# A change to a kernel

A Trainium2 kernel in Tile. Each change is traced through the code before it is run; then its result is given, and at the end why.

## The inputs

From the reference program:

~~~python
D_MODEL = 1024
BATCH = 1
SEQ = 512
DEPTH = 2
CTX_LEN = 256
GRID_W = 64
BLOCK_Q = 128
ROPE_THETA = 10000.0
EPS = 1e-6
GROUP_W = D_MODEL // 4
D_MIX = 4 * GROUP_W
POOL_WINDOWS = (2, 4, 8, 16)
POOL_GC = GROUP_W // len(POOL_WINDOWS)
GQA_HEADS = 4
GQA_KV_HEADS = 2
GQA_HD = GROUP_W // GQA_HEADS
HY_ORDER = 2
HY_C = GROUP_W
HY_BANDS = 8
HY_EMB = 1 + 2 * HY_BANDS
HY_FW = 64
HY_DIRS = 2
HY_DECAY_TARGET = 1e-2
HY_FAST_PCT = 0.3
HY_SLOW_PCT = 1.5
MLA_HEADS = 4
MLA_Q_RANK = D_MODEL // 4
MLA_KV_RANK = D_MODEL // 8
MLA_NOPE = GROUP_W // MLA_HEADS
MLA_ROPE = MLA_NOPE // 2
MLA_V = GROUP_W // MLA_HEADS
N_EXPERTS = 16
EC_CAPACITY = 2
EXPERT_FF = D_MODEL // 2
COL_SIZES = (GQA_KV_HEADS * GQA_HD, GQA_KV_HEADS * GQA_HD, MLA_KV_RANK, MLA_ROPE,
             GQA_HEADS * GQA_HD, MLA_Q_RANK, GROUP_W, (HY_ORDER + 1) * HY_C)
COL_SPLITS = tuple(sum(COL_SIZES[:i + 1]) for i in range(len(COL_SIZES) - 1))
IN_COLS = sum(COL_SIZES)
~~~

The reference program's inputs, by name, type and shape:

~~~text
x: float32 [1, 512, 1024]
c: float32 [1, 1024]
ctx: float32 [1, 256, 1024]
c_ctx: float32 [1024]
norm1_g: float32 [2, 1024]
norm2_g: float32 [2, 1024]
w_mod: float32 [2, 1024, 6144]
b_mod: float32 [2, 6144]
w_in: float32 [2, 1024, 1952]
w_out: float32 [2, 1024, 1024]
pool_w: float32 [2, 4, 64, 64]
pool_scale: float32 [2, 256]
gqa_qnorm_g: float32 [2, 64]
gqa_knorm_g: float32 [2, 64]
hy_conv_w: float32 [2, 3, 768]
hy_conv_b: float32 [2, 768]
hy_f_w1: float32 [2, 17, 64]
hy_f_b1: float32 [2, 64]
hy_f_w2: float32 [2, 64, 64]
hy_f_b2: float32 [2, 64]
hy_f_w3: float32 [2, 64, 1024]
hy_freq: float32 [2, 64]
hy_bias: float32 [2, 2, 256]
mla_cq_g: float32 [2, 256]
mla_w_uq: float32 [2, 256, 384]
mla_ckv_g: float32 [2, 128]
mla_w_ukv: float32 [2, 128, 512]
mla_qnorm_g: float32 [2, 96]
mla_knorm_g: float32 [2, 96]
router_w: float32 [2, 1024, 16]
exp_w_gate: float32 [2, 16, 1024, 512]
exp_w_up: float32 [2, 16, 1024, 512]
exp_w_down: float32 [2, 16, 512, 1024]
~~~

## The kernel

This version passes the check below. Parts that the changes do not touch are left out, as marked.

~~~python
import math
from contextlib import ExitStack, contextmanager
from itertools import chain
import numpy as np
import concourse.bass as bass
import concourse.tile as tile
from concourse import mybir
F32 = mybir.dt.float32
F32R = mybir.dt.float32r
U32 = mybir.dt.uint32
AF = mybir.ActivationFunctionType
OP = mybir.AluOpType
AX = mybir.AxisListType
D = 1024
SEQ = 512
CTX = 256
NT = SEQ + CTX
DEPTH = 2
EPS = 1e-6
N_EXP = 16
GRID_W = 64
GROUPS = [[(128, 256), (0, 128)], [(416, 672)], [(256, 416)], [(672, 928)], [(928, 1184)],
          [(1184, 1440)], [(1440, 1696)], [(1696, 1952)]]
GW = [sum(b - a for a, b in g) for g in GROUPS]
PADW = 816
def blocks_(a):
    k, n = a.shape
    return np.ascontiguousarray(a.reshape(k // 128, 128, n).transpose(1, 0, 2).reshape(128, -1)).astype(np.float32)
# ... lines 29 to 37 left out
    def rope(width):
        m = width // 4
        inv = 10000.0 ** (-np.arange(m) / m)
        c, s = np.zeros((SEQ, width)), np.zeros((SEQ, width))
        for h in range(2):
            ang = (pos[h].astype(f32)[:, None] * inv.astype(f32)[None, :]).astype(f32).astype(np.float64)
            o = h * width // 2
            c[:, o:o + m], c[:, o + m:o + 2 * m] = np.cos(ang), np.cos(ang)
            s[:, o:o + m], s[:, o + m:o + 2 * m] = -np.sin(ang), np.sin(ang)
        return [a.reshape(4, 128, width).transpose(1, 0, 2).reshape(128, -1) for a in (c, s)]
# ... lines 48 to 88 left out
SMALL = dict(b_mod=48, norm1_g=8, norm2_g=8, pool_scale=2, conv_w=18, conv_b=6, hy_bias=4, cq_g=2, ckv_g=1)
SMALLW = dict(pool_w=256, w_uq=768, w_ukv=512)
def offsets(d):
    o, r = 0, {}
    for k, n in d.items():
        r[k] = (o, o + n)
        o += n
    return r, o
SO, SN = offsets(SMALL)
WO, WN = offsets(SMALLW)
def layout(a):
# ... lines 100 to 103 left out
    def cols(v):
        return np.asarray(v).reshape(-1, 128).T
# ... lines 106 to 108 left out
    def kblocks(w):
        n = w.shape[-1]
        return np.ascontiguousarray(w.reshape(w.shape[0], 8, 128, n).transpose(0, 2, 1, 3)).reshape(w.shape[0], 128, 8 * n)
# ... lines 112 to 120 left out
    for l in range(2):
# ... lines 122 to 128 left out
        for g in range(4):
            s = (g % 2) * 64
            pw[s:s + 64, g // 2, s:s + 64] = a["pool_w"][l, g]
        router.append(a["router_w"][l].reshape(8, 128, 16).transpose(1, 0, 2).reshape(128, 128))
        smallw.append(np.concatenate([
            pw.reshape(128, 256),
            a["mla_w_uq"][l].reshape(2, 128, 384).transpose(1, 0, 2).reshape(128, 768), a["mla_w_ukv"][l]], axis=1))
        gains.append(np.concatenate([a["gqa_knorm_g"][l], a["gqa_qnorm_g"][l], a["mla_qnorm_g"][l], a["mla_knorm_g"][l]]))
    out["small"] = np.stack(small)
    out["smallw"], out["router"] = np.stack(smallw), np.stack(router)
# ... lines 139 to 148 left out
SLOTS = ([0, 1, 4, 2, 5, 3], 5, 4), ([0, 1, 2, 7, 8, 3, 4, 5, 6], 6, 4)
EARLY = 3, 9
LATE_STEPS = ((1, 0), (1, 2), (2, 0), (2, 2))
SCALE_BY = dict(g="vvpppv", m="vvpvpp")
EVACUATE_BY = dict(g="avaa", m="aaaa")
HYENA_BY = "pvppvvvppp"
class Pipe:
    def __init__(self):
        self.active = []
    def add(self, gen):
        self.active.append(gen)
    def tick(self, n=1):
        for _ in range(n):
            for g in list(self.active):
                if next(g, self) is self:
                    self.active.remove(g)
    def drain(self):
        while self.active:
            self.tick()
class Block:
    RING = 3
    FLIGHT = 3
    def __init__(self, ctx, tc, I, out, dbg=None):
        self.ctx, self.tc, self.nc, self.I, self.out = ctx, tc, tc.nc, I, out
        self.dbg = dbg or {}
        nc = self.nc
        enter = ctx.enter_context
        self.const = enter(tc.tile_pool(name="const", bufs=1))
        self.work = enter(tc.tile_pool(name="work", bufs=2))
        self.ring = enter(tc.tile_pool(name="ring", bufs=self.RING))
        self.ps = enter(tc.tile_pool(name="ps", bufs=1, space=bass.MemoryType.PSUM))
        self.dram = enter(tc.tile_pool(name="dram", bufs=1, space=bass.MemoryType.DRAM))
        self.run()
    def pool(self, name, bufs=1, side=None):
        kw = {"side": side} if side else {}
        return self.tc.tile_pool(name=name, bufs=bufs, reuse_waits="tile", **kw)
    def ps1(self):
        return self.ps.tile([128, 512], F32, name="b1", tag="b1", bufs=4)
    def ps2(self):
        return self.ps.tile([128, 1024], F32, name="b2", tag="b2", bufs=2)
    def dump(self, key, ap, where=None):
        if key in self.dbg:
            o = self.dbg[key]
            self.nc.sync.dma_start(o if where is None else o[where], ap)
    def load(self, src, width=2048, own=None):
        t = self.ring.tile([128, 2048], F32, name="ringt", tag="ringt") if own is None else own
        self.nc.sync.dma_start(t[:, :width], src)
        return t
    @contextmanager
    def in_order(self):
        traced = self.nc.cur_bb.bb.instructions
        n = len(traced)
        yield
        prev = None
        for i in self.nc.cur_bb.bb.instructions[n:]:
            if i.engine == mybir.EngineType.PE:
                if prev:
                    self.tc.add_manual_dep(i, prev, mybir.DependencyInfo(
                        mybir.DependencyClass.NoSync, mybir.DependencyReason.DATA), reason="in order")
                prev = i.name
    def run(self):
        nc, I = self.nc, self.I
        c = self.const
        self.cst = c.tile([128, I["cst"].shape[1]], F32, name="cst")
        nc.sync.dma_start(self.cst, I["cst"])
        self.ident = self.cst[:, 0:128]
        self.sel16 = self.cst[:, 128:144]
# ... lines 216 to 219 left out
        self.ones = c.tile([128, 1], F32, name="ones")
        nc.vector.memset(self.ones, 1.0)
        self.eps = c.tile([128, 1], F32, name="eps")
        nc.vector.memset(self.eps, EPS)
        d = self.dram
        self.xs = [d.tile([n, D], F32, name=f"xs{i}") for i, n in enumerate((SEQ, CTX))]
        self.xh = [d.tile([n, D], F32, name=f"xh{i}") for i, n in enumerate((SEQ, CTX))]
        self.spec = {(l, s): d.tile([2, 128, 2 if s == "l" else 1, 2, 2, 256], F32, name=f"spec{l}{s}")
                     for l in range(2) for s in ("l", "c") if (l, s) != (1, "c")}
        self.sqn = {k: c.tile([128, 4], F32, name=f"sqn{k[0]}{k[1]}") for k in self.spec}
        self.mrow = [d.tile([48, 2, 128], F32, name=f"mrow{l}") for l in range(2)]
        cT = c.tile([128, 8, 2], F32, name="cT")
        nc.sync.dma_start(cT, I["cT"].rearrange("p (k s) -> p k s", s=2))
        tables = self.open_layer(0)
        self.lay0 = self.lay
        self.scT = self.lay.tile([128, 8, 32], F32, name="scT")
        nc.vector.memset(self.scT, 0.0)
        nc.scalar.activation(self.scT[:, :, 0:2], cT, AF.Silu)
        self.small, self.modT = {}, {}
        self.load_small(0)
        npg, self.fcg = self.pool("norm"), self.pool("filtc")
        np_ = npg.__enter__()
        self.fc = self.fcg.__enter__()
        with self.pool("filt", side="right") as p:
            scr = dict(sp=[p.tile([128, 1024], F32, name=f"fsp{i}") for i in range(4)][::-1])
            self.filter_loads(p)
            self.filter_mlp(p, scr["sp"][3][:, :NT])
            p.tile([128, 2048], F32, name="spare")
            for k, w, n in (("od", 512, 2), ("acc", 1024, 1), ("s", 1024, 1)):
                scr[k] = [p.tile([128, w], F32, name=f"f{k}{i}") for i in range(n)]
            self.tabs["l"] = p.tile([128, 2, 2, 2, 256], F32, name="fdftl")
            scr["EO"] = [p.tile([128, 4096], F32, name="fEO")]
            scr["z"] = [self.fws]
            first = []
            for i in range(8):
                own = self.layt[:, 2048 * i - 6144:2048 * i - 4096] if i in (3, 4) else None
                first.append(self.load(I["wmod"][0, i // 2, i % 2], own=own))
                if i == 2:
                    nc.sync.dma_start(self.tabs["l"], I["fdftl"].rearrange("p (x r b f) -> p x r b f", x=2, r=2, b=2))
                if i == 4:
                    rows = self.row_loads(0, np_)
            mod = self.modulation(0, first)
            for _ in range(8):
                next(mod)
            for t, src in tables:
                nc.sync.dma_start(t, src)
            xh = self.norm_rows(np_, rows)
            self.filters(scr, "l")
        self.side = chain(mod, self.modulation(1))
        for l in range(DEPTH):
            npg, xh = self.layer(l, npg, xh) or (None, None)
    def load_small(self, l):
        nc, I, c = self.nc, self.I, self.const
        self.small[l] = c.tile([128, SN], F32, name="small", tag="small", bufs=2)
        nc.gpsimd.dma_start(self.small[l], I["small"][l])
    def open_layer(self, l):
        nc, I = self.nc, self.I
        self.layg = self.pool("lay")
        p = self.lay = self.layg.__enter__()
        n = I["cstl"].shape[1]
        self.layt = p.tile([128, max(n + WN + 320 + 1536, 4096)], F32, name="layt")
        t = self.layt[:, :n]
        tables = [(t, I["cstl"])]
        self.ropeG = [t[:, 256 * i:256 * i + 256].rearrange("p (b d) -> p b d", b=4) for i in range(2)]
        self.ropeM = [t[:, 512 + 128 * i:640 + 128 * i].rearrange("p (b d) -> p b d", b=4) for i in range(2)]
        self.edges = t[:, 768:832].rearrange("p (c e w) -> p c e w", c=2, e=4)
        self.winv = t[:, 832:834]
        self.smw = self.layt[:, n:n + WN]
        tables.append((self.smw, I["smallw"][l]))
        n += WN
        self.gr = self.layt[:, n:n + 320]
        n += 320
        self.tG = self.layt[:, n:n + 1024].rearrange("p (b i r w) -> p b i r w", b=4, i=2, r=2)
        self.tM = self.layt[:, n + 1024:n + 1536].rearrange("p (b i r w) -> p b i r w", b=4, i=2, r=2)
        tables.append((self.gr, I["gains"][l][None, :].to_broadcast([128, 320])))
        self.wr = self.const.tile([128, 128], F32, name="router", tag="router")
        return tables + [(self.wr, I["router"][l])]
    def sm(self, l, k):
        a, b = SO[k]
        return self.small[l][:, a:b]
    def modulation(self, l, first=()):
        nc = self.nc
        if l not in self.small:
            self.load_small(l)
        mod = self.const.tile([128, 96], F32, name="modT", tag="modT", bufs=2)
        self.modT[l] = mod
        bm = self.sm(l, "b_mod")
        for j in range(12):
            pt = self.ps1()
            for kh in range(2):
                w = first.pop(0) if first else self.load(self.I["wmod"][l, j, kh])
                for kk in range(4):
                    nc.tensor.matmul(pt[32 * kk:32 * kk + 32, :], self.scT[:, 4 * kh + kk, :],
                                     w[:, 512 * kk:512 * kk + 512], start=kh == 0, stop=kh == 1,
                                     tile_position=(0, 32 * kk))
            part = self.lay0.tile([128, 512], F32, name="part", tag="part", bufs=1)
            nc.scalar.activation(part, pt, AF.Copy)
            yield
            pm = self.ps1()
            for q in range(4):
                nc.tensor.transpose(pm[:, 128 * q:128 * q + 128], part[:, 128 * q:128 * q + 128], self.ident)
            m = mod[:, 8 * j:8 * j + 8].rearrange("p (q s) -> p q s", s=2)
            nc.vector.tensor_reduce(m, pm.rearrange("p (q k s) -> p q s k", q=4, k=4)[:, :, 0:2], axis=AX.X, op=OP.add)
            nc.vector.tensor_tensor(m, m, bm[:, 4 * j:4 * j + 4][:, :, None].to_broadcast([128, 4, 2]), op=OP.add)
            yield
        pr = self.ps1()
        nc.tensor.transpose(pr[:96, :128], mod, self.ident)
        row = self.lay0.tile([96, 128], F32, name="mrow", tag="mrow", bufs=1)
        nc.vector.tensor_copy(row, pr[:96, :128])
        nc.gpsimd.dma_start(self.mrow[l].rearrange("n s d -> (n s) d"), row)
        self.dump(f"mod{l}", mod)
    def mod_cols(self, l, seg, s):
        return self.modT[l].rearrange("p (g k s) -> p g k s", g=6, s=2)[:, seg, :, s]
    def scale_shift(self, l, which):
        nc = self.nc
        A = self.const.tile([128, 2, 8], F32, name=f"A{which}", tag=f"A{which}", bufs=2)
        B = self.const.tile([128, 2, 8], F32, name=f"B{which}", tag=f"B{which}", bufs=2)
        g = self.sm(l, f"norm{which}_g")
        base = 3 * (which - 1)
        for s in range(2):
            nc.vector.scalar_tensor_tensor(A[:, s], self.mod_cols(l, base + 1, s), 1.0, g, op0=OP.add, op1=OP.mult)
            nc.vector.tensor_copy(B[:, s], self.mod_cols(l, base, s))
        return A, B
    def filter_loads(self, p):
        nc, I = self.nc, self.I
        self.feats = p.tile([17, NT], F32, name="feats")
        nc.scalar.dma_start(self.feats, I["feats"])
        self.fw = p.tile([128, 1283], F32, name="fsm")
# ... lines 348 to 350 left out
        for s, nb, n, b0, p in (("l", 4, SEQ, 0, p), ("c", 2, CTX, 4, self.fc)):
            self.decay[s] = p.tile([128, nb, 256], F32, name="decay" + s)
            nc.scalar.dma_start(self.decay[s], dec[:, b0:b0 + nb])
        t = self.tabs["c"] = self.fc.tile([128, 2, 2, 1, 128], F32, name="fdftc")
        nc.scalar.dma_start(t, I["fdftc"].rearrange("p (x r b f) -> p x r b f", x=2, r=2, b=1))
    def filter_mlp(self, p, k):
        nc, w = self.nc, self.fw
        sc = p.tile([128, 3], F32, name="fsc")
# ... lines 359 to 362 left out
        for st in range(2):
# ... lines 364 to 366 left out
            u = p.tile([128, NT], F32, name="fu", tag="fu")
# ... lines 368 to 370 left out
            h = p.tile([128, NT], F32, name="fh", tag="fh", bufs=2)
            nc.scalar.activation(h, u, AF.Sin, scale=6.283184)
            src, K = h, 128
        t = self.fws = p.tile([128, 512], F32, name="fws")
# ... lines 375 to 378 left out
        H, W = self.fc.tile([128, NT], F32R, name="fhs"), self.fc.tile([128, 1024], F32R, name="fw3")
        Wl = self.fc.tile([64, 1024], F32R, name="fw3l")
# ... lines 381 to 386 left out
        self.hidd = self.dram.tile([64, 1536], F32, name="hidd")
        nc.gpsimd.dma_start(self.hidd[:, 0:512], src[64:128, 0:512])
        nc.gpsimd.dma_start(self.hidd[:, 512:1536], w[64:128, 256:1280])
    def filters(self, scr, s):
        nb, n, o0 = (4, SEQ, 0) if s == "l" else (2, CTX, 512)
        def tile(k):
            if k == "EO":
                return [scr[k][0][:, 1024 * b:1024 * b + 1024] for b in range(nb)]
            t = scr[k].pop(0)
            scr[k].append(t)
            return t[0:1] if k == "z" else t
        for _ in self.filter_spectrum(tile, self.hid[:, o0:o0 + n], self.w3, self.decay[s], self.tabs[s], nb, n,
                                      self.spec[0, s], self.sqn[0, s]):
            pass
# ... lines 401 to 408 left out
        rows = dict(EO=[t[:, 1024 * i:1024 * i + 1024] for t in (e0, e1) for i in range(2)], acc=b[:, :1024],
                    s=b[:, 1024:2048], z=c[0:1, 512:1024])
        turn = dict(od=[b[:, 1024:2048], c[:, 1024:2048]], sp=[a[:, :1024], a[:, 1024:2048], c[:, :1024]])
        def tile(k):
            if k in rows:
                return rows[k]
            t = turn[k].pop(0)
            turn[k].append(t)
            return t
# ... lines 418 to 473 left out
    def layer(self, l, npg, xh):
        nc, I, tc = self.nc, self.I, self.tc
# ... lines 476 to 478 left out
        side = Pipe()
        if not last:
            side.add(self.side)
        otp = [self.pool(f"oT{i}", side="right") for i in range(4)]
        self.oT = [[None] * 8, [None] * 8]
        wid = SEQ if last else NT
        def alloc(i, ks):
            p = otp[i].__enter__()
            for h in range(2):
                t = p.tile([128, len(ks), wid], F32R, name=f"oT{h}")
                for j, k in enumerate(ks):
                    self.oT[h][k] = t[:, j]
        alloc(0, (0, 1))
        gp = otp[1].__enter__()
        self.G = gp.tile([128, 3072], F32, name="rowsG", tag="rowsG").rearrange("p (b w) -> p b w", b=6)
        def mla_out():
            t = gp.tile([128, 3072], F32R, name="oTm", tag="rowsG")
            for j in range(4):
                self.oT[j % 2][6 + j // 2] = t[:, wid * j:wid * j + wid]
        with ExitStack() as rows_stack:
            cvg = self.pool("cv")
            with self.pool("hT", side="right") as hp:
                hT = [hp.tile([128, 8, NT], F32R, name=f"hT{i}") for i in range(2)]
                self.norm1(l, hT, xh, A1, B1)
                if not l:
                    g = self.G.rearrange("p b w -> p (b w)")
                    od = self.fc.tile([128, 512], F32, name="fod")
                    scr = {k: [self.fc.tile([128, w], F32, name="f" + k)] for k, w in (("s", 1024), ("sp", 1024), ("z", 512))}
                    self.filters(dict(scr, od=[od], EO=[g[:, 0:2048]], acc=[g[:, 2048:3072]]), "c")
                    self.fcg.__exit__(None, None, None)
                self.conv_tables(l, last)
                self.gain_tables(l)
                npg.__exit__(None, None, None)
                rows = rows_stack.enter_context(self.pool("rows"))
                self.MQ = rows.tile([128, 6, 384], F32, name="rowsMQ")
                self.MK = rows.tile([128, 6, 384], F32, name="rowsMK")
                self.MV = rows.tile([128, 6, 256], F32, name="rowsMV")
                self.rsq = rows.tile([128, 6, 12], F32, name="rsq")
                self.cv = cvg.__enter__().tile([128, 6, wid], F32, name="cv")
                self.project_in(l, hT, last, side)
            alloc(2, (4, 5))
            alloc(3, (2, 3))
            with self.pool("probs", side="right") as pp:
                ag, hyg, am = self.pool("attG", side="right"), self.pool("hy"), self.pool("attM")
                hy = Pipe()
                for g in self.hyena(l, hyg.__enter__(), last):
                    hy.add(g)
                def hyena_done():
                    hy.drain()
                    for g in (hyg, cvg):
                        g.__exit__(None, None, None)
                    return am.__enter__()
# ... lines 531 to 543 left out
        slots = own + rest if last else rest[:-n4] + own + rest[-n4:]
        rings = dict(ring2=r2p, ringt=self.ring)
        first = {t: r2p.tile([128, 2048], F32, name=t, tag=t) for t in [f"ring2{i}" for i in range(n2)]}
        W, load = self.expert_loads(l, rings, slots, first, n2 if last else self.FLIGHT)
# ... lines 548 to 555 left out
        self.xn = xp.tile([128, nb, D], F32, name="xn")
# ... lines 557 to 566 left out
        for _ in late:
            pass
        for o in [wog] + otp[::-1]:
            o.__exit__(None, None, None)
        r3g, xgg, mg, r4g = [self.pool(n, side="right") for n in ("ring3", "xg", "moe", "ring4")]
        r3, xgp = r3g.__enter__(), xgg.__enter__()
        mp = mg.__enter__()
        xg0 = None
        if not last:
            xg0 = xgp.tile([128, 8, 128], F32, name="xg0", tag="xg0", bufs=2)
            self.gather_rows(self.slot_matrix(rp, sel[0], 0), A2, B2, xg0)
        rpg.__exit__(None, None, None)
        xpg.__exit__(None, None, None)
        rings["ring3"], rings["ring4"] = r3, r4g.__enter__()
        rwg = self.pool("raw", side="right")
        if not last:
            self.rawp = rwg.__enter__()
        self.moe(l, mp, xgp, sel, xg0, A2, B2, last, W, load, len(slots) - early)
        for o in (rkg, r2g, r4g, mg, xgg) if last else (r2g, rwg, r4g, mg, xgg):
            o.__exit__(None, None, None)
        nxt = None
        if not last:
            tables = self.open_layer(l + 1)
            npg = self.pool("norm")
            np_ = npg.__enter__()
            rows = self.row_loads(l + 1, np_)
            for t, src in tables:
                nc.sync.dma_start(t, src)
            nxt = npg, self.norm_rows(np_, rows)
        r3g.__exit__(None, None, None)
        return nxt
    def xsrc(self, l):
        return [self.I["xin"][0:SEQ], self.I["xin"][SEQ:NT]] if l == 0 else self.xs
    def gain_tables(self, l):
        nc, gr = self.nc, self.gr
        for tab, rp, go, w in ((self.tG, self.ropeG, (0, 64), 64), (self.tM, self.ropeM, (128 + 64, 224 + 64), 32)):
            m = w // 4
            for i in range(2):
                g = gr[:, go[i]:go[i] + w]
                nc.gpsimd.tensor_tensor(tab[:, :, i, 0, :], rp[0], g[:, None, :].to_broadcast([128, 4, w]), op=OP.mult)
                for h in range(2):
                    for x in range(2):
                        o, q = 2 * m * h + m * x, 2 * m * h + m * (1 - x)
                        nc.gpsimd.tensor_tensor(tab[:, :, i, 1, o:o + m], rp[1][:, :, o:o + m],
                                                g[:, q:q + m][:, None, :].to_broadcast([128, 4, m]), op=OP.mult)
    def conv_tables(self, l, last):
        nc, c = self.nc, self.lay
        self.cw, self.cb, self.hb = {}, {}, {}
        for s in ("l",) if last else ("l", "c"):
            q = self.sqn[l, s]
            rs = c.tile([128, 4], F32, name="rsn" + s)
            nc.vector.reciprocal(rs, q)
            w = c.tile([128, 3, 6], F32, name="cw" + s)
            b = c.tile([128, 6], F32, name="cb" + s)
            h = c.tile([128, 2, 2], F32, name="hb" + s)
# ... lines 622 to 629 left out
    def split(self, hi, lo, src, eng="act"):
        nc = self.nc
        if eng == "act":
            nc.scalar.activation(hi, src, AF.Copy)
        else:
            nc.vector.tensor_copy(hi, src)
        nc.vector.tensor_tensor(lo, src, hi.bitcast(F32), op=OP.subtract)
    def rstd(self, out, ss, n):
        nc = self.nc
        nc.scalar.activation(out, ss, AF.Sqrt, bias=self.eps, scale=1.0 / n)
        nc.vector.reciprocal(out, out)
    def row_loads(self, l, p):
        rows = []
        for s, nb in ((0, 4), (1, 2)):
            for b in range(nb):
                x = p.tile([128, D], F32, name="xrow", tag="xrow", bufs=6)
                self.nc.sync.dma_start(x, self.xsrc(l)[s][128 * b:128 * b + 128])
                rows.append(x)
        return rows
    def norm_rows(self, p, rows):
        nc, out = self.nc, []
        for s, nb in ((0, 4), (1, 2)):
            for b in range(nb):
                x = rows.pop(0)
                j = p.tile([128, D], F32, name="junk", tag="junk", bufs=1)
                ss = self.work.tile([128, 1], F32, name="ss", tag="ss", bufs=4)
                nc.scalar.activation(j, x, AF.Square, accum_out=ss)
                r = self.work.tile([128, 1], F32, name="rs", tag="rs", bufs=4)
                self.rstd(r, ss, D)
                d = p.tile([128, 128], F32, name="diag", tag="diag", bufs=6)
                nc.vector.tensor_scalar(d, self.ident, r, None, op0=OP.mult)
                out.append((x, d))
        self.npool = p
        return out
    def norm1(self, l, hT, xh, A1, B1):
        nc, p = self.nc, self.npool
        for s, b0, nb in ((0, 0, 4), (1, 4, 2)):
            o = 128 * b0
            w = 128 * nb
            for k in range(8):
                pt = self.ps1()
                for i in range(nb):
                    x, d = xh[b0 + i]
                    nc.tensor.matmul(pt[:, 128 * i:128 * i + 128], x[:, 128 * k:128 * k + 128], d, start=True, stop=True)
                a, b = A1[:, s, k:k + 1], B1[:, s, k:k + 1]
                hi, lo = hT[0][:, k, o:o + w], hT[1][:, k, o:o + w]
                nc.scalar.activation(hi, pt[:, :w], AF.Identity, bias=b, scale=a)
                t = p.tile([128, 512], F32, name="h32", tag="h32", bufs=3)[:, :w]
                if k % 2:
                    nc.vector.tensor_scalar(t, pt[:, :w], a, b, op0=OP.mult, op1=OP.add)
                    nc.gpsimd.tensor_tensor(lo, t, hi.bitcast(F32), op=OP.subtract)
                else:
                    nc.vector.tensor_scalar(t, hi.bitcast(F32), b, None, op0=OP.subtract)
                    nc.vector.scalar_tensor_tensor(lo, pt[:, :w], a, t, op0=OP.mult, op1=OP.subtract)
    def project_in(self, l, hT, last, side):
        nc = self.nc
        wpg, rpg, plg = [self.pool(n, side="right") for n in ("win", "rtmp", "pl")]
        upg = self.pool("up")
        wp, rp = wpg.__enter__(), rpg.__enter__()
        def split_group(g):
            w = self.load(self.I[f"win{g}"][l], 8 * GW[g])
            n = GW[g]
            hi, lo = [], []
            for k in range(8):
                a = wp.tile([128, 256], F32R, name="whi", tag="whi", bufs=8)
                b = wp.tile([128, 256], F32R, name="wlo", tag="wlo", bufs=8)
                self.split(a[:, :n], b[:, :n], w[:, n * k:n * k + n])
                hi.append(a[:, :n])
                lo.append(b[:, :n])
            return hi, lo
        def tok_major(hi, lo, b, n):
            pt = self.ps1()
            t = slice(128 * b, 128 * b + 128)
            for k in range(8):
                nc.tensor.matmul(pt[:, :n], hT[0][:, k, t], hi[k], start=k == 0, stop=False)
                nc.tensor.matmul(pt[:, :n], hT[0][:, k, t], lo[k], start=False, stop=False)
                nc.tensor.matmul(pt[:, :n], hT[1][:, k, t], hi[k], start=False, stop=k == 7)
            return pt
        def col_major(hi, lo, c, ctx):
            pt = self.ps2()
            cs = slice(128 * c, 128 * c + 128)
            for k in range(8):
                for w, h, first, end in ((hi, 0, True, False), (lo, 0, False, False), (hi, 1, False, True)):
                    for a, b in ((0, 512), (512, 768)) if ctx else ((0, 512),):
                        nc.tensor.matmul(pt[:, a:b], w[k][:, cs], hT[h][:, k, a:b],
                                         start=first and k == 0, stop=end and k == 7)
            return pt
# ... lines 717 to 721 left out
        for x, g in enumerate(order):
            hi, lo = w.pop(g)
            todo = qblocks if g == 3 else blocks
            for b in todo:
# ... lines 726 to 730 left out
                else:
                    pt = tok_major(hi, lo, b, n)
                    if g == 2 or g == 3:
                        raw = rp.tile([128, 256], F32, name="raw", tag="raw", bufs=3)
# ... lines 735 to 746 left out
        up = self.up = upg.__enter__().tile([128, 2, PADW], F32, name="up")
# ... lines 748 to 773 left out
    def rope_add(self, p, dst, src, tab, b, heads, m, tag):
        nc = self.nc
        w = 4 * m
        C = tab[0][:, None, :].to_broadcast([128, heads, w])
        t = p.tile([128, heads, w], F32, name="rt" + tag, tag="rt" + tag, bufs=2)
# ... lines 779 to 787 left out
    def gqa_rows(self, l, p, b, has_q):
# ... lines 789 to 791 left out
        X = self.G[:, b, 128:512].rearrange("p (h d) -> p h d", d=64)
        sq = p.tile([128, 6, 64], F32, name="sqg", tag="sqg", bufs=1)
# ... lines 794 to 800 left out
        for i, (h0, h1) in enumerate(((0, 2), (2, 6))):
            if i and not has_q:
                continue
            Y = X[:, h0:h1]
# ... lines 805 to 809 left out
    def low_rank(self, l, p, raw, parts, gain, n):
        nc = self.nc
        st = self.work.tile([128, 2], F32, name="mst", tag="mst", bufs=4)
        jk = p.tile([128, 256], F32, name="mjk", tag="mjk", bufs=1)
# ... lines 814 to 816 left out
        rr = self.work.tile([128, 1], F32, name="mrr", tag="mrr", bufs=4)
        self.rstd(rr, st[:, 0:1], n)
        yield
        pt = self.ps1()
# ... lines 821 to 823 left out
        xT = p.tile([128, 2, 128], F32, name="mxT", tag="mxT", bufs=2)
# ... lines 825 to 828 left out
    def mla_k_rows(self, l, p, b, raw):
# ... lines 830 to 834 left out
        K = self.MK[:, b].rearrange("p (h d) -> p h d", h=4)
# ... lines 836 to 838 left out
        sq = p.tile([128, 4, 96], F32, name="sqm", tag="sqm", bufs=1)
        nc.scalar.activation(sq[:, :, 0:64], K[:, :, 0:64], AF.Square)
        rk = self.work.tile([128, 4], F32, name="mrk", tag="mrk", bufs=2)
# ... lines 842 to 847 left out
        kr = p.tile([128, 1, 32], F32, name="mkr", tag="mkr", bufs=2)
# ... lines 849 to 855 left out
    def mla_q_rows(self, l, p, b, raw):
# ... lines 857 to 862 left out
        Q = self.MQ[:, b].rearrange("p (h d) -> p h d", h=4)
        nc.scalar.activation(self.MQ[:, b], pq[:, :384], AF.Copy, scale=rr)
        sq = p.tile([128, 4, 96], F32, name="sqm", tag="sqm", bufs=1)
# ... lines 866 to 876 left out
        else:
            nc.vector.tensor_tensor(Q, Q, gq[:, None, :].to_broadcast([128, 4, 96]), op=OP.mult)
    def attention(self, l, p, first, hy, hyena_done, mla_out, last, side):
        qn = 4 if last else 6
        ops = {}
# ... lines 882 to 897 left out
        def step(new=None):
            queue.insert(0, new)
            for g in queue:
                if g is not None:
                    next(g, None)
            del queue[2:]
# ... lines 904 to 939 left out
    def attend(self, p, kind, pair, i, ks, qs):
# ... lines 941 to 943 left out
        P = {h: self.probs(p, kind, qs[h], ks[h], i, h % 2, kb)
# ... lines 945 to 957 left out
    def t_raw(self, srcs, w):
        pt = self.ps1()
        for i, s in enumerate(srcs):
            self.nc.tensor.transpose(pt[:w, 128 * i:128 * i + 128], s, self.ident)
        return pt
    def t_pair(self, p, srcs, mode):
        tag, n = ("qop", 1) if mode == "stack" else ("kop", 2)
        out = [[p.tile([128, NT], F32R, name=tag, tag=tag, bufs=4) for _ in range(n)] for h in range(2)]
# ... lines 966 to 980 left out
    def t_in(self, p, srcs, tag):
        out = [p.tile([128, NT], F32R, name=tag, tag=tag, bufs=4) for _ in range(2)]
        for x in range(0, len(srcs), 3):
            part = srcs[x:x + 3]
            pt = self.t_raw(part, 96)
            c = slice(128 * x, 128 * x + 128 * len(part))
            self.split(out[0][:96, c], out[1][:96, c], pt[:96, :128 * len(part)])
            yield
        return out
    def probs(self, p, kind, q, k, i, x, kb):
        nc = self.nc
        k0, n = 128 * kb[0], 128 * len(kb)
        S = self.ps2()
        c = slice(128 * i, 128 * i + 128)
        K = 128 if kind == "g" else 96
# ... lines 996 to 1000 left out
        nm = self.work.tile([128, 1], F32, name="nm", tag="nm", bufs=6)
        nc.vector.tensor_reduce(nm, S[:, :n], axis=AX.X, op=OP.max, negate=True)
        P = p.tile([128, NT], F32, name="P", tag="P", bufs=4)
        sm = self.work.tile([128, 1], F32, name="sm", tag="sm", bufs=6)
# ... lines 1005 to 1014 left out
    def probs_t(self, p, P, nk, kind, h):
        nc = self.nc
        PT = p.tile([128, 6, 128], F32, name="PT", tag="PT", bufs=4)
# ... lines 1018 to 1028 left out
    def hyena(self, l, p, last):
        nc, I = self.nc, self.I
        tabs = {"l": [self.load(I["dftl"][:, 2048 * d:2048 * d + 2048]) for d in range(2)]}
        if not last:
            t = self.load(I["dftc"], 1024)
            tabs["c"] = [t[:, 0:512], t[:, 512:1024]]
        scr = [p.tile([128, 4096], F32, name="hyscr"), self.layt]
        def chain(c):
            for s, nb, n, o0 in (("l", 2, SEQ, 0), ("c", 1, CTX, 512))[:1 if last else 2]:
                tab = [t.rearrange("p (x r b f) -> p x r b f", x=2, r=2, b=nb) for t in tabs[s]]
                yield from self.hyena_chain(scr[c], l, s, nb, n, o0, c, tab)
        return [chain(c) for c in range(2)]
    def hyena_chain(self, scr, l, s, nb, n, o0, c, tab):
# ... lines 1042 to 1045 left out
        F = scr[:, 0:w].rearrange("p (f r t c) -> p f r t c", f=nb, r=2, t=2)
        za, zb = scr[:, w:w + w // 2], scr[:, w + w // 2:2 * w]
        Z = scr[:, 2 * w:3 * w].rearrange("p (r f x c) -> p r f x c", r=2, f=nb, x=2)
        U = scr[:, 2 * w:3 * w].rearrange("p (f x r c) -> p f x r c", f=nb, x=2, r=2)
        Y = scr[:, 3 * w:4 * w].rearrange("p (r f x c) -> p r f x c", r=2, f=nb, x=2)
        Q = [q.rearrange("p (f x c) -> p f x c", f=nb, x=2) for q in (za, zb)]
        A, B = F[:, :, 0], F[:, :, 1]
        H = lambda i: nc.gpsimd if HYENA_BY[i] == "p" else nc.vector
# ... lines 1054 to 1104 left out
    def multipool(self, l, p, last):
        nc = self.nc
        u = self.up
        W = PADW
# ... lines 1109 to 1111 left out
        for c in range(2):
            F = p.tile([128, W], F32, name="pF", tag="pF")
            T = p.tile([128, W], F32, name="pT", tag="pT")
# ... lines 1115 to 1120 left out
            else:
                T2 = p.tile([128, W], F32, name="pT2", tag="pT2")
# ... lines 1123 to 1139 left out
    def project_loads(self, l, wp, xsrc, last):
        nc = self.nc
        ws = [self.load(self.I["wout"][l, g]) for g in range(3)]
        gB = []
        for s in range(1 if last else 2):
            t = wp.tile([128, 8, 128], F32, name=f"gB{s}")
            nc.sync.dma_start(t, self.mrow[l][16:24, s, :][None].to_broadcast([128, 8, 128]))
            gB.append(t.rearrange("p k d -> p (k d)"))
            for b in range(4) if not s else range(2):
                nc.sync.dma_start(self.xn[:, 4 * s + b], xsrc[s][128 * b:128 * b + 128])
        return ws, gB
    def project_out(self, l, wp, rp, xp, ws, gB, last, A2, B2, late):
# ... lines 1152 to 1155 left out
        R = {s: self.route_tables(rp, s, A2, B2) for s in streams}
        self.ss = rp.tile([128, nb, 4], F32, name="ss2")
        self.rs2 = xp.tile([128, nb], F32, name="rs2")
        pipe = Pipe()
        sel = {}
        for g in range(4):
            w = ws[g]
            hi, lo = [], []
            for k in range(8):
                a = wp.tile([128, 256], F32R, name="whi", tag="whi", bufs=nw)
                b = wp.tile([128, 256], F32R, name="wlo", tag="wlo", bufs=nw)
# ... lines 1167 to 1170 left out
            for s in streams:
                for b in range(4 * s, 4 if not s else 6):
# ... lines 1173 to 1178 left out
                    m = wp.tile([128, 256], F32, name="mixed", tag="mixed", bufs=2)
# ... lines 1180 to 1199 left out
    def route_tables(self, p, s, A2, B2):
        nc = self.nc
        wr = self.wr.rearrange("p (k e) -> p k e", k=8)
        wa = p.tile([128, 8, 32], F32, name=f"wa{s}")
# ... lines 1204 to 1208 left out
        rb = p.tile([128, 16], F32, name=f"rb{s}")
        nc.vector.tensor_copy(rb, pb[:, :16])
        lg = p.tile([128, 2, 2, 16], F32, name=f"lg{s}")
        return dict(wa=wa, rb=rb, lg=lg)
    def route_part(self, l, p, s, b, g, R, last):
# ... lines 1214 to 1216 left out
        j = p.tile([128, 256], F32, name="sqj", tag="sqj", bufs=1)
# ... lines 1218 to 1222 left out
        pt = self.ps1()
        for k in range(2):
            nc.tensor.transpose(pt[:, 128 * k:128 * k + 128], x[:, 128 * k:128 * k + 128], self.ident)
        if not i:
            R["xT"] = p.tile([128, 2, 256 if s else 512], F32, name=f"xT{s}", tag=f"xT{s}", bufs=2)
# ... lines 1228 to 1244 left out
        xh = p.tile([128, D], F32, name="xh", tag="xh", bufs=1)
        nc.gpsimd.tensor_scalar(xh, self.xn[:, b], rs, 1.0, op0=OP.mult, op1=OP.mult)
        nc.gpsimd.dma_start(self.xh[s][128 * i:128 * i + 128], xh)
    def route_logits(self, p, s, g, R, last):
# ... lines 1249 to 1263 left out
        part = p.tile([128, 512], F32, name="lpart", tag="lpart", bufs=1)[:, :n]
# ... lines 1265 to 1271 left out
    def route_stream(self, l, p, s, R, sel):
# ... lines 1273 to 1278 left out
        if not s:
            e = self.work.tile([128, 1], F32, name="expw", tag="expw", bufs=1)
# ... lines 1281 to 1286 left out
    def route(self, l, p, s, lg):
# ... lines 1288 to 1290 left out
        L = lg[:, :nj]
# ... lines 1292 to 1295 left out
        if l == DEPTH - 1:
            room = [self.rawp.tile([128, D], F32, name="rank", tag="graw0", bufs=1), 0]
            def tile(n, tag):
                a = room[1]
                room[1] += n
                return room[0][:, a:a + n]
        else:
            def tile(n, tag):
                return p.tile([128, n], F32, name=tag, tag=tag, bufs=1 if tag[:2] == "tk" else 2)
# ... lines 1305 to 1317 left out
        W = [tile(256, f"tk{i}")[:32, :n] for i in range(2)]
# ... lines 1319 to 1344 left out
        ti = self.const.tile([128, 2, 16], F32, name=f"ti{s}", tag=f"ti{s}", bufs=1)
# ... lines 1346 to 1352 left out
        gidx = self.const.tile([128, 8], U32, name=f"gidx{s}", tag=f"gidx{s}", bufs=1)
# ... lines 1354 to 1356 left out
        sidx = self.const.tile([128, 16], U32, name=f"sidx{s}", tag=f"sidx{s}", bufs=1)
        nc.vector.tensor_scalar(sidx, ti[:, 1], float(rep), self.off[:, s:s + 1], op0=OP.mult, op1=OP.add)
        return dict(gate=ti[:, 0], index=ti[:, 1], sidx=sidx, gidx=gidx, cap=cap, rep=rep, s=s)
    def modulate(self, t, pt, s, A2, B2):
        nc = self.nc
        for k in range(8):
            src = pt[:, 128 * k:128 * k + 128]
            if k % 2:
                nc.vector.tensor_scalar(t[:, k], src, A2[:, s, k:k + 1], B2[:, s, k:k + 1], op0=OP.mult, op1=OP.add)
            else:
                nc.scalar.activation(t[:, k], src, AF.Identity, bias=B2[:, s, k:k + 1], scale=A2[:, s, k:k + 1])
    def slot_matrix(self, p, S, g):
        nc = self.nc
        pi = self.ps1()
        for q in range(2):
            e = 2 * g + q
            nc.tensor.matmul(pi[:, 64 * q:64 * q + 64], S["index"][:64, e:e + 1].to_broadcast([64, 128]), self.ident[:64, :64],
                             start=True, stop=True)
        oh = p.tile([128, 512], F32, name="onehot", tag="lpart", bufs=1).rearrange("p (b s) -> p b s", b=4)
        for b in range(4):
            nc.vector.tensor_scalar(oh[:, b], pi[:, :128], self.tok[:, b:b + 1], self.rs2[:, b:b + 1],
                                    op0=OP.is_equal, op1=OP.mult)
        return oh
    def gather_rows(self, oh, A2, B2, t):
        nc = self.nc
        for h in range(2):
            pt = self.ps1()
            for k in range(4):
                for b in range(4):
                    c = 512 * h + 128 * k
                    nc.tensor.matmul(pt[:, 128 * k:128 * k + 128], self.xn[:, b, c:c + 128], oh[:, b], start=b == 0, stop=b == 3)
            for k in range(4):
                u = 4 * h + k
                nc.vector.tensor_scalar(t[:, u], pt[:, 128 * k:128 * k + 128], A2[:, 0, u:u + 1], B2[:, 0, u:u + 1],
                                        op0=OP.mult, op1=OP.add)
    def expert_loads(self, l, rings, slots, first, early):
# ... lines 1393 to 1400 left out
        def load(n):
            for _ in range(n):
                i, (key, src) = next(ahead, (0, (None, None)))
                if key is not None:
                    tag, bufs = slots[place[i]]
                    W[key] = first.pop(tag, None) or rings[tag[:5]].tile([128, 2048], F32, name=tag, tag=tag, bufs=bufs)
                    d = self.nc.sync.dma_start(W[key], src)
                    if i >= early:
                        self.tc.add_manual_dep(d.ins, flight[-self.FLIGHT], mybir.DependencyInfo(
                            mybir.DependencyClass.Sync, mybir.DependencyReason.DATA), reason="few loads in flight")
                    flight.append(d.ins.name)
        return W, load
    def moe(self, l, p, xp, sel, xg0, A2, B2, last, W, load, slots):
# ... lines 1414 to 1418 left out
        G2 = p.tile([128, 4, 128], F32, name="G2")
        for q in range(2):
            nc.gpsimd.dma_start(G2[64 * q:64 * q + 64], self.mrow[l][40 + 4 * q:44 + 4 * q, 0][None].to_broadcast([64, 4, 128]))
        if not last:
            G2c = p.tile([128, 2, 128], F32, name="G2c")
# ... lines 1424 to 1426 left out
        def fetch(S, g):
            s = S["s"]
            raw = raws[s] = (p if s else self.rawp).tile([128, D], F32, name=f"graw{s}", tag=f"graw{s}", bufs=1)
            nc.gpsimd.indirect_dma_start(out=raw, out_offset=None, in_=self.xh[s],
                                         in_offset=bass.IndirectOffsetOnAxis(ap=S["gidx"][:, g:g + 1], axis=0))
        def gather(S, g):
            s = S["s"]
            raw = raws.pop(s)
            pt = self.ps2()
            for k in range(8):
                nc.tensor.transpose(pt[:, 128 * k:128 * k + 128], raw[:, 128 * k:128 * k + 128], self.ident)
            t = (p if s else xp).tile([128, 8, 128], F32, name=f"xg{s}", tag=f"xg{s}", bufs=2)
            self.modulate(t, pt, s, A2, B2)
            xg[s, g] = t
            if g + 1 < N_EXP // S["rep"]:
                fetch(S, g + 1)
        def scatter(S, e, py, n, gain, dst):
            y = p.tile([128, n], F32, name=f"y{S['s']}", tag=f"y{S['s']}", bufs=nb)
            nc.vector.scalar_tensor_tensor(y, py[:, :n], S["gate"][:, e:e + 1], gain.rearrange("p k d -> p (k d)"),
                                           op0=OP.mult, op1=OP.mult)
            nc.gpsimd.indirect_dma_start(
                out=dst.rearrange("t (h d) -> (t h) d", h=D // n),
                out_offset=bass.IndirectOffsetOnAxis(ap=S["sidx"][:, e:e + 1], axis=0), in_=y, in_offset=None,
                compute_op=OP.add)
        def glu(pa, n, tag):
            sg = p.tile([64, n], F32, name="sg" + tag, tag="sg" + tag, bufs=nb)
            nc.scalar.activation(sg[:, :n], pa[0:64, :n], AF.Silu)
            nc.vector.tensor_tensor(sg[:, :n], pa[64:128, :n], sg[:, :n], op=OP.mult)
            return sg[:, :n]
        def expert(e):
            wg, wu, wd = [[W.pop((e, m, i)) for i in range(2)] for m in "gud"]
            X = xg[0, e // 2]
# ... lines 1459 to 1491 left out
            hT = p.tile([128, nh, 64], F32, name="hTm", tag="hTm", bufs=nb)
# ... lines 1493 to 1527 left out
def body(tc, I, out, dbg=None):
    with ExitStack() as ctx:
        Block(ctx, tc, I, out, dbg)
def kernel(**inputs):
    import concourse.bacc as bacc
    from concourse.bass_utils import run_bass_kernel_spmd
    arrays = layout(inputs)
    nc = bacc.Bacc("TRN2", target_bir_lowering=False, num_devices=1)
    I = {k: nc.dram_tensor(k, v.shape, mybir.dt.from_np(v.dtype), kind="ExternalInput").ap() for k, v in arrays.items()}
    out = nc.dram_tensor("out_0_dram", (SEQ, D), F32, kind="ExternalOutput").ap()
    with tile.TileContext(nc, schedule_with_timeline_sim=True) as tc:
        body(tc, I, out)
    r = run_bass_kernel_spmd(nc, [arrays], core_ids=[0])
    return r.results[0]["out_0_dram"].reshape(1, SEQ, D)
~~~

## The check

Each version is built for the chip and then run in the instruction-level simulator with its race detector on. The run must end, and the outputs must be finite and agree with the reference within bounds. A version can fail by a data race, a semaphore race, a deadlock, NaN or inf, wrong values, a read of memory that it has not written, or a refusal by the build. The simulator fills memory that was never written with NaN and refuses most reads of bytes that still belong to an earlier tile. Tile gives a tile its slot at its first write; tiles of one tag take their slots in the order in which the code first writes them, while other ready work may be reordered; a deadlock over slots is found when the kernel is built.

## Change 1, to the kernel above

~~~diff
--- before.py
+++ after.py
@@ -148,6 +148,7 @@
     return {k: np.ascontiguousarray(v) for k, v in out.items()}
 SLOTS = ([0, 1, 4, 2, 5, 3], 5, 4), ([0, 1, 2, 7, 8, 3, 4, 5, 6], 6, 4)
 EARLY = 3, 9
+SPLIT = 6
 LATE_STEPS = ((1, 0), (1, 2), (2, 0), (2, 2))
 SCALE_BY = dict(g="vvpppv", m="vvpvpp")
 EVACUATE_BY = dict(g="avaa", m="aaaa")
@@ -228,7 +229,7 @@
                      for l in range(2) for s in ("l", "c") if (l, s) != (1, "c")}
         self.sqn = {k: c.tile([128, 4], F32, name=f"sqn{k[0]}{k[1]}") for k in self.spec}
         self.mrow = [d.tile([48, 2, 128], F32, name=f"mrow{l}") for l in range(2)]
-        cT = c.tile([128, 8, 2], F32, name="cT")
+        cT = self.cT = c.tile([128, 8, 2], F32, name="cT")
         nc.sync.dma_start(cT, I["cT"].rearrange("p (k s) -> p k s", s=2))
         tables = self.open_layer(0)
         self.lay0 = self.lay
@@ -265,7 +266,7 @@
                 nc.sync.dma_start(t, src)
             xh = self.norm_rows(np_, rows)
             self.filters(scr, "l")
-        self.side = chain(mod, self.modulation(1))
+        self.side = chain(mod, self.modulation(1, j1=SPLIT))
         for l in range(DEPTH):
             npg, xh = self.layer(l, npg, xh) or (None, None)
     def load_small(self, l):
@@ -297,22 +298,25 @@
     def sm(self, l, k):
         a, b = SO[k]
         return self.small[l][:, a:b]
-    def modulation(self, l, first=()):
+    def modulation(self, l, first=(), j0=0, j1=12, p=None, scT=None):
         nc = self.nc
         if l not in self.small:
             self.load_small(l)
-        mod = self.const.tile([128, 96], F32, name="modT", tag="modT", bufs=2)
-        self.modT[l] = mod
+        if not j0:
+            self.modT[l] = self.const.tile([128, 96], F32, name="modT", tag="modT", bufs=2)
+        mod = self.modT[l]
         bm = self.sm(l, "b_mod")
-        for j in range(12):
+        p, scT = p or self.lay0, self.scT if scT is None else scT
+        for j in range(j0, j1):
             pt = self.ps1()
             for kh in range(2):
                 w = first.pop(0) if first else self.load(self.I["wmod"][l, j, kh])
+                w = w() if callable(w) else w
                 for kk in range(4):
-                    nc.tensor.matmul(pt[32 * kk:32 * kk + 32, :], self.scT[:, 4 * kh + kk, :],
+                    nc.tensor.matmul(pt[32 * kk:32 * kk + 32, :], scT[:, 4 * kh + kk, :],
                                      w[:, 512 * kk:512 * kk + 512], start=kh == 0, stop=kh == 1,
                                      tile_position=(0, 32 * kk))
-            part = self.lay0.tile([128, 512], F32, name="part", tag="part", bufs=1)
+            part = p.tile([128, 512], F32, name="part", tag="part", bufs=1)
             nc.scalar.activation(part, pt, AF.Copy)
             yield
             pm = self.ps1()
@@ -322,9 +326,11 @@
             nc.vector.tensor_reduce(m, pm.rearrange("p (q k s) -> p q s k", q=4, k=4)[:, :, 0:2], axis=AX.X, op=OP.add)
             nc.vector.tensor_tensor(m, m, bm[:, 4 * j:4 * j + 4][:, :, None].to_broadcast([128, 4, 2]), op=OP.add)
             yield
+        if j1 < 12:
+            return
         pr = self.ps1()
         nc.tensor.transpose(pr[:96, :128], mod, self.ident)
-        row = self.lay0.tile([96, 128], F32, name="mrow", tag="mrow", bufs=1)
+        row = p.tile([96, 128], F32, name="mrow", tag="mrow", bufs=1)
         nc.vector.tensor_copy(row, pr[:96, :128])
         nc.gpsimd.dma_start(self.mrow[l].rearrange("n s d -> (n s) d"), row)
         self.dump(f"mod{l}", mod)
@@ -500,6 +506,11 @@
             with self.pool("hT", side="right") as hp:
                 hT = [hp.tile([128, 8, NT], F32R, name=f"hT{i}") for i in range(2)]
                 self.norm1(l, hT, xh, A1, B1)
+                if l:
+                    for _ in self.late_mod[0]:
+                        pass
+                    self.between.__exit__(None, None, None)
+                    self.late_mod[2].__exit__(None, None, None)
                 if not l:
                     g = self.G.rearrange("p b w -> p (b w)")
                     od = self.fc.tile([128, 512], F32, name="fod")
@@ -587,12 +598,45 @@
         nxt = None
         if not last:
             tables = self.open_layer(l + 1)
-            npg = self.pool("norm")
+            npg, wmg = self.pool("norm"), self.pool("wm")
             np_ = npg.__enter__()
-            rows = self.row_loads(l + 1, np_)
+            scT = np_.tile([128, 8, 32], F32, name="scT1")
+            nc.gpsimd.memset(scT, 0.0)
+            nc.scalar.activation(scT[:, :, 0:2], self.cT, AF.Silu)
+            slots = [("wm", 3)] * 12
+            slots[3] = slots[4] = ("ringt", self.RING)
+            wm, todo = wmg.__enter__(), [(j, h) for j in range(SPLIT, 12) for h in range(2)]
+            ready = []
+            def fetch(n=1):
+                for _ in range(n):
+                    if todo:
+                        j, h = todo.pop(0)
+                        tag, bufs = slots.pop(0)
+                        w = (wm if tag == "wm" else self.ring).tile([128, 2048], F32, name=tag, tag=tag, bufs=bufs)
+                        nc.sync.dma_start(w, I["wmod"][l + 1, j, h])
+                        ready.append(w)
+            def take():
+                if not ready:
+                    fetch()
+                return ready.pop(0)
+            self.win0 = self.load(I["win2"][l + 1], 8 * GW[2])
+            fetch(5)
+            mod = self.modulation(l + 1, [take] * 12, SPLIT, 12, np_, scT)
             for t, src in tables:
                 nc.sync.dma_start(t, src)
+            self.between = self.in_order()
+            self.between.__enter__()
+            next(mod)
+            fetch(2)
+            next(mod)
+            next(mod)
+            rows = self.row_loads(l + 1, np_)
+            fetch(1)
+            next(mod)
+            next(mod)
             nxt = npg, self.norm_rows(np_, rows)
+            next(mod)
+            self.late_mod = mod, fetch, wmg
         r3g.__exit__(None, None, None)
         return nxt
     def xsrc(self, l):
@@ -667,6 +711,10 @@
             o = 128 * b0
             w = 128 * nb
             for k in range(8):
+                if l and (k in (1, 2, 4, 5) if not s else k in (1, 2)):
+                    next(self.late_mod[0], None)
+                    if k in (1, 4):
+                        self.late_mod[1](2)
                 pt = self.ps1()
                 for i in range(nb):
                     x, d = xh[b0 + i]
@@ -687,7 +735,7 @@
         upg = self.pool("up")
         wp, rp = wpg.__enter__(), rpg.__enter__()
         def split_group(g):
-            w = self.load(self.I[f"win{g}"][l], 8 * GW[g])
+            w = self.win0 if l and g == 2 else self.load(self.I[f"win{g}"][l], 8 * GW[g])
             n = GW[g]
             hi, lo = [], []
             for k in range(8):
~~~

### Trace

1. Hunks in order.
 - `SPLIT = 6`: a constant.
 - `self.cT`: names the existing const tile.
 - `self.side = chain(mod, self.modulation(1, j1=SPLIT))`: the side pipe handles only j 0..5 of layer 1.
 - `modulation`: gains j0, j1, p, scT and callable weights. modT is made only if j0 is 0, and an early return is taken for j1 < 12. Its tags include part, mrow and b1.
 - `layer`, after `norm1`: finishes the late generator, exits `between`, exits pool wm.
 - End of `layer(0)`: pool wm (3 slots of 8 KiB), `scT1`, `win0` in ringt, `fetch`/`take`, and an in-order bracket on PE.
 - `norm1`: `next(self.late_mod[0])` and fetches between k steps.
 - `split_group`: uses `win0` for g == 2 in layer 1.

2. Is every j of layer 1 computed once? The side part runs j = 0..5, then `if j1 < 12: return`. The late part runs `range(6, 12)` with two yields per j, so 12 yields and then the tail. At the end of layer 0, `next(mod)` occurs six times, covering j = 6, 7, 8 in both halves. In `norm1`, s=0 gives k = 1, 2, 4, 5 (j9a, j9b, j10a, j10b), and s=1 gives k = 1, 2 (j11a, j11b). The loop `for _ in self.late_mod[0]` then runs the tail: transpose, row, store to `self.mrow[1]`. The counts close at 12.

3. Does something read modT columns before they are written? `mod` column 8j..8j+7 under `(g k s)` with 16 columns per g means seg 0 is j 0,1 and seg 1 is j 2,3. `scale_shift(l, 1)` reads segs 0 and 1, both below SPLIT. `scale_shift(l, 2)` reads segs 3 and 4, j 6..9. Its call is in left-out lines. In layer 0 only `for _ in range(8): next(mod)` (j 0..3) precedes `self.layer`, and the rest is in the side pipe, so a layer-start call for seg 3 would already read unwritten columns there. The printed flow therefore places it after the projections, and in layer 1 the late part ends before `project_in`. `mrow` is read in `project_loads` (rows 16:24) and `moe` (rows 40 on), whose work follows the store; the DRAM tile carries the dependence.

4. Names and state. At the first `next` of the late generator, `mod = self.modT[l]` needs `modT[1]`, made by the side generator with j0 = 0. Its drain is in left-out lines, but the old code needed the same generator finished for layer 1. `self.small[1]` is loaded there too. In the closure `fetch`, `l` is the frame of layer 0, so `I["wmod"][l + 1, j, h]` is still index 1 when called from layer 1's `norm1`. The name `slots` is rebound only after `self.moe(..., len(slots) - early)`; `expert_loads` received its own argument.

5. Weight order. `[take] * 12` serves six j, two per j; `first.pop(0) if first` never falls to `self.load`. `ready` is filled in the order of `todo`, the same (j, h) order as the takes. Do loads that return tiles trip `callable(w)`? A tile or access pattern has no call use in the printed code, so w passes through.

6. wm slots by hand. `fetch(5)`: (6,0),(6,1),(7,0) in wm 0,1,2; (7,1),(8,0) in ringt. After j6a, `fetch(2)`: (8,1) on slot 0, (9,0) on slot 1; their old readers, j6 matmuls, are already traced. After j7a, `fetch(1)`: (9,1) on slot 2, old reader j7a traced. At k=1, after j9a: (10,0) over (8,1), read by j8a; (10,1) over (9,0), read by j9a. At k=4, after j10a: (11,0) over (9,1); (11,1) over (10,0), both read. At s=1, k=1 `todo` is empty. The total is 5+2+1+2+2 = 12, equal to `len(slots)`. No write waits on a later reader.

7. ringt. `win0`, (7,1), (8,0) fill its three slots; no other ringt tile is written before `project_in`. Can `win0` block later loads? Its reader is `split_group(2)`. The group order is in left-out lines. If 2 comes first, second or third, the remaining two slots serve whatever precedes it, so nothing waits. A later position could matter only if slots rotated strictly; the name `win0` points to first. Its width is 8*160 = 1280, within 2048, from the same `I["win2"][1]`.

8. The in-order bracket. `between` is entered before j6a and exited after the tail. It chains each PE instruction to the preceding traced one. Can this close a cycle? Each PE instruction depends only on earlier traced work: weights as in step 6, rows from `row_loads`, b1 tiles in code order. The row loads wait for scatters of the MoE, whose PE work is outside and before the bracket. A chain that follows trace order adds no backward edge.

9. Pools. The left stack is lay, norm, wm. In layer 1 `cvg` is only constructed, and hT, oT and rowsG are on the right. wm exits first, then `npg` after `gain_tables`. That is stack order. `part` and `mrow` now live in np_, whose exit follows the tail, and the gpsimd store reads `row` as a tracked access.

10. Space in the layer-1 norm phase, per partition: ring 24 KiB, oT0 8, rowsG 12, hT 48, norm 24+4+3+6 plus 1+2+0.5 = 40.5, wm 24, layt about 17: roughly 173.5 plus const and small tiles. Layer 0's same phase holds ring 24, oT 12, rowsG 12, hT 48, norm 37, layt, scT and part about 20.5, and the filter-constant pool about 27: about 180.5 plus the same const. The new peak is below one that builds. At the end of layer 0, norm and wm sit beside only ring3 on the right, with moe, xg, raw and ring4 gone.

11. Operands. `nc.gpsimd.memset(scT, 0.0)` is SBUF, legal for that engine, and covers all 32 columns; the Silu then writes columns 0:2 from `self.cT`, a const tile nobody overwrites. The write-after-write across engines is tracked. Matmul shapes match the old ones: stationary [128,32], output 32 partitions at 32kk, one bank of 512. Does the interleaving in `norm1` share a bank between groups? Each `self.ps1()` is its own full-bank tile; the four column tiles sit in different quadrants, and the Trainium skill's PSUM page makes has_written bits per bank and quadrant, so their starts do not clear each other.

12. Row data. `row_loads` moved after some modulation; it still reads `self.xs` after all scatters are traced. The tables now load before the rows, into layt of layer 1 and the router tile, with old readers traced earlier.

13. Weighing: no fault found. The riskiest new access is the reuse of wm slots across the layer boundary, closed by `next(self.late_mod[0], None)` standing before `self.late_mod[1](2)`. What remains open is the unseen group order for `win0` and the place of the seg 3/4 reads. The forecast is that the version passes.

Verdict before the run: it passes the check (chance of passing: 84 in 100).

### Result

The version passed the check. It also gave the right result on a Trainium2 chip.

## Why change 1 passed

A near version produced NaN or inf:

~~~text
NonfiniteError: mrow1_86 has 131072 nan elements, 100%
~~~

From that version to this one:

~~~diff
--- before.py
+++ after.py
@@ -508,4 +508,6 @@
                 self.norm1(l, hT, xh, A1, B1)
                 if l:
+                    for _ in self.late_mod[0]:
+                        pass
                     self.between.__exit__(None, None, None)
                     self.late_mod[2].__exit__(None, None, None)
@@ -629,6 +631,6 @@
             next(mod)
             next(mod)
+            rows = self.row_loads(l + 1, np_)
             fetch(1)
-            rows = self.row_loads(l + 1, np_)
             next(mod)
             next(mod)
@@ -711,7 +713,7 @@
             for k in range(8):
                 if l and (k in (1, 2, 4, 5) if not s else k in (1, 2)):
+                    next(self.late_mod[0], None)
                     if k in (1, 4):
                         self.late_mod[1](2)
-                    next(self.late_mod[0], None)
                 pt = self.ps1()
                 for i in range(nb):
~~~

The easiest place to break is the end of the split generator. For `range(6, 12)`, `modulation` yields 12 times, and the transpose, `row` and the store to `self.mrow[l]` come after the twelfth. The calls supply exactly 12: six `next(mod)` at the end of layer 0 and six in `norm1` (k 1, 2, 4, 5, then 1, 2). Only a thirteenth resumption traces the tail, and `for _ in self.late_mod[0]` supplies it before wm and norm are closed.

The near version lacks that loop, so nothing writes `mrow[1]`. `project_loads` then reads rows 16:24 broadcast to `[128, 8, 128]`, which is 131072 elements. That is the message's count, 100% NaN for `mrow1_86`. That this is the read which failed is an inference from the size, likely but not named.

The rule is from the code: text after a generator's last yield runs only on one more resumption. The NaN of unwritten memory is the checker's fill. The hunk with the loop explains the message.

The trace in hindsight. The forecast was right. Step 2 decided it: 12 yields, six and six calls, and the loop that "runs the tail". Step 13 names the wm slot reuse as riskiest, while the near run failed on the missing tail that step 2 had already closed. Steps 3 and 4 rested on left-out lines for the second `scale_shift` call and the side drain, step 7 on the unseen group order, step 5 on the assumption that a tile is not callable. The pass settles these for this program.

To carry over. When a generator's work is split over explicit `next` calls, count its yields against the calls and find the extra resumption that runs the code after the last yield, above all a store that later reads need.
